# A change to a kernel

A Trainium2 kernel in raw Bass. Each change is traced through the code before it is run; then its result is given, and at the end why.

## The inputs

From the reference program:

~~~python
D_MODEL = 1024
BATCH = 1
SEQ = 512
DEPTH = 1
DEC_BATCH = 8
DEC_SEQ = 1
PAST_LEN = 1024
PAGE_SIZE = 128
MIX_WIDTH = D_MODEL
MLA_WIDTH = D_MODEL // 2
POOL_WIDTH = MIX_WIDTH - MLA_WIDTH
MLA_HEADS = 4
V_HEAD = MLA_WIDTH // MLA_HEADS
QK_NOPE = 128
QK_ROPE = 64
Q_LORA = 384
KV_LORA = 256
MLA_SCALE = (QK_NOPE + QK_ROPE) ** -0.5
Q_BLOCK = 128
POOL_WINDOWS = (2, 4, 8, 16)
POOL_GROUPS = len(POOL_WINDOWS)
POOL_GROUP_W = POOL_WIDTH // POOL_GROUPS
POOL_STATE = max(POOL_WINDOWS) - 1
N_MEM = 256
MEM_HEADS = 4
MEM_HEAD_DIM = D_MODEL // MEM_HEADS
MEM_SCALE = MEM_HEAD_DIM ** -0.5
D_FF = -(-8 * D_MODEL // (3 * 256)) * 256
IN_WIDTH = Q_LORA + KV_LORA + QK_ROPE + POOL_WIDTH
ROPE_THETA = 10000.0
EPS = 1e-6
kernel_name = "hymba_mla_pool_memxattn_step"
~~~

The reference program's inputs, by name, type and shape:

~~~text
x_prompt: float32 [1, 512, 1024]
x_sample: float32 [8, 1, 1024]
mem_prompt: float32 [1, 256, 1024]
cache_kv_latent: float32 [1, 80, 128, 256]
cache_k_rope: float32 [1, 80, 128, 64]
cache_pool: float32 [1, 8, 15, 512]
cache_mem_k: float32 [1, 8, 256, 4, 256]
cache_mem_v: float32 [1, 8, 256, 4, 256]
page_table: int32 [8, 8]
norm_mix: float32 [1, 1024]
w_in: float32 [1, 1024, 1216]
q_norm: float32 [1, 384]
w_uq: float32 [1, 384, 768]
kv_norm: float32 [1, 256]
w_uk: float32 [1, 256, 4, 128]
w_uv: float32 [1, 256, 4, 128]
w_pool: float32 [1, 4, 128, 128]
pool_scale: float32 [1, 512]
w_out: float32 [1, 1024, 1024]
norm_x: float32 [1, 1024]
mem_norm: float32 [1, 1024]
w_xq: float32 [1, 1024, 1024]
w_mk: float32 [1, 1024, 1024]
w_mv: float32 [1, 1024, 1024]
w_xo: float32 [1, 1024, 1024]
norm_ffn: float32 [1, 1024]
w_gate: float32 [1, 1024, 2816]
w_up: float32 [1, 1024, 2816]
w_down: float32 [1, 2816, 1024]
norm_final: float32 [1024]
~~~

## The kernel

This version passes the check below. Parts that the changes do not touch are left out, as marked.

~~~python
from contextlib import ExitStack
import numpy as np
import concourse.bass as bass
from concourse import mybir
F32 = mybir.dt.float32
F32R = mybir.dt.float32r
I32 = mybir.dt.int32
ALU = mybir.AluOpType
ACT = mybir.ActivationFunctionType
AX = mybir.AxisListType.X
P = 128
D = 1024
KD = D // P
TP = 512
NB = 8
T = TP + NB
TH = T // 2
HALF = [(0, TH), (TH, T)]
PROMPT = [(0, TH), (TH, TP)]
NH = 4
QL, KVL, RP, PW = 384, 256, 64, 512
NOPE = 128
QH = NOPE + RP
KQ = QL // P
PAGE, NPG = 128, 8
NPHYS = 80
TPP = PAGE * NPG // P
NMEM = 256
MD = 256
FF = 2816
NF = FF // P
WINDOWS = (2, 4, 8, 16)
NST = 15
EPS = 1e-6
MLA_SCALE = float(QH) ** -0.5
MEM_SCALE = float(MD) ** -0.5
BIG = -3.0e38
G_MIX, G_X, G_FFN, G_FIN, G_MEM, G_PS, G_Q, G_KV = 0, 8, 16, 24, 32, 40, 44, 47
NG = 49
NC_CONST = 3 * P + 2 * T + 4 * 16
RAW, SPL = 2, 3
RING = 6
S_IN = 0
S_UQ = S_IN + 10
S_POOL = S_UQ + 3
S_UV = S_POOL + 1
S_OUT = S_UV + 1
S_MK = S_OUT + KD
S_MV = S_MK + KD
S_XQ = S_MV + KD
S_XO = S_XQ + KD
S_FFN = S_XO + KD
S_DOWN = S_FFN + 2 * NF
DPART = [(0, 8), (8, 16), (16, 22)]
NSLOT = S_DOWN + 3 * KD
class Order:
    def __init__(self, keys):
        self.at = {k: n for n, k in enumerate(keys)}
        assert len(self.at) == len(keys)
    def __getitem__(self, key):
        return self.at[key]
def units():
    return [(h, i) for h in range(NH) for i in range(4)]
# ... lines 64 to 219 left out
ROOTS = ["n1", "nq", "nkv", "mem", "nx", "nf", "nz"]
def in_value(m, f):
    if m < 3:
        return ("cq", m, f)
    if m < 5:
        return ("ckv", m - 3, f)
    return ("krx", f) if m == 5 else ("up", m - 6, f)
BY_LOW = ("wuk", "py", "ql", "pt", "uv", "pv", "uvs", "mt", "cpt", "cpv")
BY_VALUE = {
# ... lines 229 to 234 left out
def build(nc, a, consts, outs):
    (y_p, y_s, o_kvp, o_krp, o_poolp, o_mk, o_mv, o_kvs, o_krs, o_pools) = outs
    BANK, VAL, SPLIT = Order(bank_order()), Order(val_order()), Order(split_order())
    ctx = ExitStack()
    with ctx:
        base = -(-nc.sbuf_base // 64) * 64
        RB = T * 4
        where = {"at": base}
        def take(n):
            at = where["at"]
            where["at"] = at + -(-n // 32) * 32
            assert where["at"] <= nc.sbuf_usable_end, where["at"]
            return at
        def at(name, shape, dt, offset):
            return nc.alloc_sbuf_tensor_at(name, [P] + shape, dt, offset=offset)
        def keep(name, shape, dt=F32):
            return at(name, shape, dt, take(4 * int(np.prod(shape))))
        xT = keep("xT", [KD, T])
# ... lines 253 to 255 left out
        ident = keep("ident", [P])
        perm = keep("perm", [P])
        mask = keep("mask", [P])
        rcnt = keep("rcnt", [4, 16])
        ones = keep("ones", [P])
        gT = keep("gT", [64])
        rstd = keep("rstd", [T])
# ... lines 263 to 270 left out
        cols = keep("cols", [8, NB, NH])
        diag = keep("diag", [NB * NH])
        osv = keep("osv", [2, NH, NB])
        ps_ = keep("ps_", [4, NB])
        page_ids = keep("page_ids", [NB * NPG], I32)
        b0 = take(16 * RB)
        B_hi = at("B_hi", [KD, T], F32R, b0)
        B_lo = at("B_lo", [KD, T], F32R, b0 + KD * RB)
# ... lines 279 to 281 left out
        g0 = where["at"]
# ... lines 283 to 285 left out
        rope_s = keep("rope_s", [T])
        cT = keep("cT", [2, T])
        kr = keep("kr", [T])
        cT_hi = keep("cT_hi", [2, TP], F32R)
        cT_lo = keep("cT_lo", [2, TP], F32R)
        kr_hi = keep("kr_hi", [TP], F32R)
        kr_lo = keep("kr_lo", [TP], F32R)
        cn_hi = keep("cn_hi", [4, KVL], F32R)
        cn_lo = keep("cn_lo", [4, KVL], F32R)
        wuk_hi = keep("wuk_hi", [NH, KVL], F32R)
        wuk_lo = keep("wuk_lo", [NH, KVL], F32R)
        cp_T = at("cp_T", [4, NB * NST], F32, a0 + 4 * RB)
        o_cq = take(6 * RB)
        cqg_hi = at("cqg_hi", [3, T], F32R, o_cq)
        cqg_lo = at("cqg_lo", [3, T], F32R, o_cq + 3 * RB)
        PT_hi = at("PT_hi", [4, TP], F32R, o_cq)
        prob = at("prob", [2, TP], F32, o_cq + 4 * TP * 4)
        o_ring = take(20480)
        c_ring = at("c_ring", [2, TPP, KVL], F32, o_ring)
        r_ring = at("r_ring", [2, TPP, RP], F32, o_ring + 16384)
        x_nat = at("x_nat", [5, D], F32, o_ring)
        up = at("up", [4, NST + T], F32, o_ring)
        ws1 = at("ws1", [NST + T], F32, o_ring + 8576)
        ws2 = at("ws2", [NST + T], F32, o_ring + 10720)
        pm = at("pm", [T], F32, o_ring + 12864)
# ... lines 311 to 317 left out
        o_b1, o_b2, o_b3 = b0, b0 + 4 * RB, b0 + 12 * RB
# ... lines 319 to 330 left out
        smp_nat = at("smp_nat", [KVL + RP], F32, o_b3 + 5120)
        us_nat = at("us_nat", [PW], F32, g0)
        ut_nat = at("ut_nat", [PW], F32, g0 + RB)
        cTs = at("cTs", [2, 2, TPP, P], F32, b0)
        rTs = at("rTs", [2, TPP // 2, P], F32, b0 + 16384)
        Dm = at("Dm", [NB, TPP, NH], F32, b0 + 20480)
        Pm = at("Pm", [NB, TPP, NH], F32, b0 + 21504)
# ... lines 338 to 374 left out
        ps = ctx.enter_context(nc.psum_tensor("ps", [P, 8, 512], F32))
        accS, accO = ps[:, 6], ps[:, 7]
        def sem(name):
            return ctx.enter_context(nc.semaphore(name))
# ... lines 379 to 384 left out
        hi, lo = sem("hi"), sem("lo")
# ... lines 386 to 388 left out
        consts_in, gains_in, x_in, wuk_in, cp_in, rope_in, ids_in, mem_in = (
            sem(n) for n in ("consts_in", "gains_in", "x_in", "wuk_in", "cp_in", "rope_in", "ids_in", "mem_in"))
        ones_set, pads_set = sem("ones_set"), sem("pads_set")
        winsum = sem("winsum")
        c_in = [sem(f"c_in{i}") for i in range(2)]
        c_used = [sem(f"c_used{i}") for i in range(2)]
        kv_in = [sem(f"kv_in{i}") for i in range(K3)]
        v_used = sem("v_used")
        mem_sq = sem("mem_sq")
# ... lines 398 to 400 left out
        stored = sem("stored")
        kv_st = sem("kv_st")
        y_st = [sem(f"y_st{i}") for i in range(2)]
        def gain(row):
            return gT[:, row:row + 1]
        def full(eng, key):
            n = BANK[key]
            eng.wait_ge(bank_full[n % RING], n // RING + 1)
            return ps[:, n % RING]
        own_frees = [0] * RING
        free_count = {}
        for n, key in enumerate(bank_order()):
            if key[0] not in BY_LOW and key[0] not in BY_VALUE:
                own_frees[n % RING] += 1
                free_count[key] = own_frees[n % RING]
        def freed(eng, key):
            if key[0] in BY_LOW:
                eng.wait_ge(lo, SPLIT[key] + 1)
            elif key[0] in BY_VALUE:
                eng.wait_ge(val, VAL[BY_VALUE[key[0]](*key[1:])] + 1)
            else:
                eng.wait_ge(bank_free[BANK[key] % RING], free_count[key])
        def frees(ins, key):
            assert key in free_count
            ins.then_inc(bank_free[BANK[key] % RING], 1)
        w_in, w_uq, w_uv = a["w_in"][0], a["w_uq"][0], a["w_uv"][0]
        def columns(w, c0, k0=0, k1=KD, n=P):
            return w[k0 * P:k1 * P, c0:c0 + n].rearrange("(k p) n -> p k n", p=P)
        slots = []
        def slot(k, n, parts):
            slots.append((k, n, parts))
# ... lines 432 to 480 left out
        def pieces(s):
            n = slots[s][0] * slots[s][1]
            return [(0, n // 2), (n // 2, n)]
        def w(s, k, c0=0, n=P):
            o = k * slots[s][1] + c0
            return whi[:, s % SPL, o:o + n], wlo[:, s % SPL, o:o + n]
        block = ctx.enter_context(nc.Block())
        @block.sync
        def _(sp):
            def load_w(s):
                if s >= RAW:
                    sp.wait_ge(w_lo, 2 * (s - RAW + 1))
                k, n, parts = slots[s]
                view = wraw[:, s % RAW, 0:k * n].rearrange("p (k n) -> p k n", k=k)
                for c0, width, src in parts:
                    sp.dma_start(view[:, :, c0:c0 + width], src).then_inc(w_loaded[s % RAW], 16)
            c = 0
            for t, n in ((ident, P), (perm, P), (mask, P)):
                sp.dma_start(t[:, :], consts[:, c:c + n]).then_inc(consts_in, 16)
                c += n
            row = 0
            for name, n in (("norm_mix", 8), ("norm_x", 8), ("norm_ffn", 8), ("norm_final", 8), ("mem_norm", 8),
                            ("pool_scale", 4), ("q_norm", 3), ("kv_norm", 2)):
                g = a[name] if name == "norm_final" else a[name][0]
                sp.dma_start(gains[row:row + n, :], g.rearrange("(c p) -> c p", p=P)).then_inc(gains_in, 16)
                row += n
            sp.dma_start(x_nat[0:NB, 4, :], a["x_sample"].rearrange("b t d -> (b t) d")).then_inc(x_in, 16)
# ... lines 508 to 512 left out
            sp.dma_start(cp_nat[0:NB * NST, :], a["cache_pool"][0].rearrange("b t c -> (b t) c")).then_inc(cp_in, 16)
            sp.dma_start(rope_c[:, :], consts[:, c:c + T]).then_inc(rope_in, 16)
            sp.dma_start(rope_s[:, :], consts[:, c + T:c + 2 * T]).then_inc(rope_in, 16)
            sp.dma_start(rcnt[:, :, :], consts[:, c + 2 * T:].rearrange("p (g n) -> p g n", g=4)).then_inc(rope_in, 16)
            sp.dma_start(page_ids[0:1, :], a["page_table"].rearrange("(o b) i -> o (b i)", o=1)).then_inc(ids_in, 16)
            sp.dma_start(o_pools[0, :, 0:NST - 1, :], a["cache_pool"][0, :, 1:NST, :]).then_inc(stored, 16)
            for s in range(2, S_OUT + 3):
                load_w(s)
            kv_pages = a["cache_kv_latent"][0].rearrange("n (p j) r -> n p j r", j=TPP)
            kr_pages = a["cache_k_rope"][0].rearrange("n (p j) r -> n p j r", j=TPP)
            sp.wait_ge(ids_in, 16)
            sp.wait_ge(lo, SPLIT["pm", 3] + 1)
            full(sp, ("ut",))
            for keys in (True, False):
                with sp.Fori(0, NB // 2) as it:
                    for u in range(2):
                        sp.wait_ge(c_used[u], it + (0 if keys else NB // 2))
                        for i in range(NPG):
                            page = sp.value_load(page_ids[0:1, bass.ds(it * 2 * NPG + (u * NPG + i), 1)],
                                                 min_val=0, max_val=NPHYS - 1)
                            rows = slice(16 * i, 16 * i + 16)
                            sp.dma_start(c_ring[rows, u, :, :],
                                         kv_pages[bass.ds(page, 1)].rearrange("o p j r -> (o p) j r")).then_inc(c_in[u], 16)
                            if keys:
                                sp.dma_start(r_ring[rows, u, :, :],
                                             kr_pages[bass.ds(page, 1)].rearrange("o p j r -> (o p) j r")).then_inc(c_in[u], 16)
            sp.wait_ge(lo, SPLIT["uvs",] + 1)
            for t in range(2):
                sp.dma_start(m_nat[:, t, :], a["mem_prompt"][0, t * P:(t + 1) * P, :]).then_inc(mem_in, 16)
# ... lines 542 to 544 left out
            for n in range(2 * NB):
# ... lines 546 to 549 left out
                src = a["cache_mem_k" if n < NB else "cache_mem_v"][0, n % NB]
                sp.dma_start(kv_ring[:, n % K3, :, :], src.rearrange("(p m) h d -> p m (h d)", m=2)).then_inc(kv_in[n % K3], 16)
            for s in range(S_XO + 2, NSLOT):
                load_w(s)
            sp.wait_ge(stored, 16 * 7)
            sp.wait_ge(kv_st, 32)
            sp.wait_ge(y_st[0], 48)
            sp.wait_ge(y_st[1], 32)
        @block.gpsimd
        def _(gp):
            steps, done = [0], [0]
            def step(ins):
                steps[0] += 1
                ins.then_inc(gp_step, 1)
                gp.wait_ge(gp_step, steps[0])
            gp.memset(ones[:, :], 1.0).then_inc(ones_set, 1)
            gp.wait_ge(ones_set, 1)
            def squares(norm, src, chunks, at_):
                prev = {"n1": None, "nq": "n1", "nkv": "nq", "nx": "nkv", "nf": "nx", "nz": "nf"}[norm]
                for c in range(chunks):
                    for f in (0, 1):
                        if norm == "n1":
                            gp.wait_ge(val, VAL["x1", c] + 1 if f == 0 else VAL["xs1",] + 1)
                        else:
                            gp.wait_ge(val, VAL[src, c, f] + 1)
                        if c == 0 and prev:
                            full(gp, ("ssq", prev, f))
                        c0, c1 = HALF[f]
                        x = at_(c)[:, c0:c1]
                        if c == 0:
                            step(gp.tensor_tensor(acc[:, c0:c1], x, x, ALU.mult))
                        else:
                            step(gp.tensor_tensor(sq[:, :], x, x, ALU.mult))
                            ins = gp.tensor_tensor(acc[:, c0:c1], acc[:, c0:c1], sq[:, :], ALU.add)
                            if c == chunks - 1:
                                ins.then_inc(sums, 1)
                                done[0] += 1
                                gp.wait_ge(sums, done[0])
                            else:
                                step(ins)
            squares("n1", "x1", KD, lambda c: xT[:, c, :])
            full(gp, ("in", 0, 0))
            gp.memset(up[:, :, 0:NST], 0.0).then_inc(pads_set, 1)
            gp.wait_ge(pads_set, 1)
            squares("nq", "cq", 3, lambda c: cq[:, c, :])
            squares("nkv", "ckv", 2, lambda c: cT[:, c, :])
            full(gp, ("in", 9, 1))
            for i, t in enumerate((qr_hi, qr_lo)):
                for h in range(NH):
                    r0 = RP * (1 - h % 2)
                    gp.memset(t[r0:r0 + RP, h, :].bitcast(F32), 0.0).then_inc(pads_set, 1)
                    gp.wait_ge(pads_set, NH * i + h + 2)
            for g in range(4):
                gp.wait_ge(val, VAL["up", g, 1] + 1)
                if g:
                    gp.wait_ge(val, VAL["pm", g - 1] + 1)
                src = up[:, g, :]
                n = NST + T
                for lvl in range(g + 1):
# ... lines 609 to 611 left out
                    if lvl == g:
                        ins.then_inc(winsum, 1)
                        gp.wait_ge(winsum, g + 1)
                    else:
                        step(ins)
                    src = dst
            squares("nx", "xo1", KD, lambda c: xT[:, c, :])
            squares("nf", "xo2", KD, lambda c: xT[:, c, :])
            squares("nz", "xo3", KD, lambda c: xT[:, c, :])
        @block.scalar
        def _(act):
            splits = [0]
            def split_w(s):
                if s >= NSLOT:
                    return
                act.wait_ge(w_loaded[s % RAW], landed[s])
                if s >= SPL:
                    used(act, s - SPL)
                for c0, c1 in pieces(s):
                    act.activation(whi[:, s % SPL, c0:c1], wraw[:, s % RAW, c0:c1], ACT.Copy).then_inc(w_hi, 1)
            def high(key, dst, src, scale=1.0):
                assert SPLIT[key] == splits[0], key
                splits[0] += 1
                act.activation(dst, src, ACT.Copy, scale=scale).then_inc(hi, 1)
            def after(key):
                act.wait_ge(val, VAL[key] + 1)
            def stage(key, dst, src):
                frees(act.activation(dst, src, ACT.Copy), key)
            def roots(norm, t):
                after(("ms", norm) if norm == "mem" else ("ms", norm, 1))
                act.activation(t, t, ACT.Sqrt).then_inc(root, 1)
# ... lines 643 to 701 left out
            for t in range(4):
                freed(act, ("ct", t))
                high(("cn", t), cn_hi[:, t, :], c_nat[:, t, :])
            act.dma_start(o_kvp[0, 0].rearrange("(t p) r -> p t r", p=P), c_nat[:, :, :]).then_inc(stored, 16)
            freed(act, ("kt",))
            act.dma_start(o_krp[0, 0].rearrange("(t p) r -> p t r", p=P), kr_nat[:, :, :]).then_inc(stored, 16)
            freed(act, ("smp",))
            act.dma_start(o_kvs[0].rearrange("b t r -> (b t) r"), smp_nat[0:NB, 0:KVL]).then_inc(stored, 16)
            act.dma_start(o_krs[0].rearrange("b t r -> (b t) r"), smp_nat[0:NB, KVL:KVL + RP]).then_inc(stored, 16)
            freed(act, ("us",))
            act.dma_start(o_pools[0, :, NST - 1, :], us_nat[0:NB, :]).then_inc(stored, 16)
            freed(act, ("ut",))
            act.dma_start(o_poolp[0, 0], ut_nat[0:NST, :]).then_inc(stored, 16)
            for r in (0, 1):
                high(("ql", 0, r), ql_hi[:, r, :], full(act, ("ql", 0, r)))
            split_w(S_UV + 2)
            us = units()
            def exps(n):
                h, i = us[n]
                b = full(act, ("s", h, i))
                after(("negm", h, i))
                frees(act.activation(prob[:, n % 2, 0:(i + 1) * P], b[:, 0:(i + 1) * P], ACT.Exp,
                                     bias=stat[:, 1, n % 2:n % 2 + 1], scale=MLA_SCALE,
                                     accum_out=stat[:, 2, n % 2:n % 2 + 1]), ("s", h, i))
# ... lines 726 to 746 left out
            after(("dif",))
            act.activation(Pm[:, :, :, :], Dm[:, :, :, :], ACT.Exp, scale=MLA_SCALE).then_inc(s_exp, 1)
            act.activation(cols[:, 5], cols[:, 4], ACT.Exp, scale=MLA_SCALE).then_inc(s_exp, 1)
            after(("osum",))
            high(("osum",), ols_hi[:, :, :, :], osv[:, :, :, :])
# ... lines 752 to 798 left out
            def cexps(h):
                after(("cnegm", h))
                for ip in (0, 1):
                    b = full(act, ("cs", h, ip))
                    for i in (0, 1):
                        c = 2 * ip + i
                        ins = act.activation(Pc[:, h % 2, ip, i, :], b[:, i * NMEM:(i + 1) * NMEM], ACT.Exp,
                                             bias=cstat[:, 1, h % 2, c:c + 1], scale=MEM_SCALE,
                                             accum_out=cstat[:, 2, h % 2, c:c + 1])
                    frees(ins, ("cs", h, ip))
# ... lines 809 to 852 left out
        def _(dve):
            steps, splits, vals = [0], [0], [0]
            def step(ins):
                steps[0] += 1
                ins.then_inc(dve_step, 1)
                dve.wait_ge(dve_step, steps[0])
            def value(key, ins):
                assert VAL[key] == vals[0], key
                vals[0] += 1
                ins.then_inc(val, 1)
            def own(key):
                dve.wait_ge(val, VAL[key] + 1)
            def settle():
                dve.wait_ge(val, vals[0])
                if splits[0]:
                    dve.wait_ge(lo, splits[0])
            def rest(dst, src, high, g=None):
                if g is None:
                    return dve.tensor_tensor(dst, src, high.bitcast(F32), ALU.subtract)
                return dve.scalar_tensor_tensor(dst, src, g, high.bitcast(F32), ALU.mult, ALU.subtract)
            def low(key, dst, src, high, g=None):
                assert SPLIT[key] == splits[0], key
                splits[0] += 1
                dve.wait_ge(hi, SPLIT[key] + 1)
                rest(dst, src, high, g).then_inc(lo, 1)
            def split_w(s):
                if s >= NSLOT:
                    return
                for i, (c0, c1) in enumerate(pieces(s)):
                    dve.wait_ge(w_hi, 2 * s + i + 1)
                    rest(wlo[:, s % SPL, c0:c1], wraw[:, s % RAW, c0:c1], whi[:, s % SPL, c0:c1]).then_inc(w_lo, 1)
            def inverse_rms(norm, width, dst):
                for f, (c0, c1) in enumerate(HALF):
                    b = full(dve, ("ssq", norm, f))
                    value(("ms", norm, f), dve.tensor_scalar(dst[:, c0:c1], b[:, 0:TH], 1.0 / width, EPS, ALU.mult, ALU.add))
                dve.wait_ge(root, ROOTS.index(norm) + 1)
                step(dve.reciprocal(dst[:, :], dst[:, :]))
            def add_residual(key, out_key, m, f):
                c0, c1 = HALF[f]
                b = full(dve, key)
                settle()
                ins = dve.tensor_tensor(xT[:, m, c0:c1], b[:, 0:TH], xT[:, m, c0:c1], ALU.add)
                value(out_key, ins)
            def scaled(key, dst, r, f, out_key):
                c0, c1 = HALF[f]
                b = full(dve, key)
                settle()
                ins = dve.tensor_tensor(dst, b[:, 0:TH], r[:, c0:c1], ALU.mult)
                value(out_key, ins)
# ... lines 902 to 913 left out
            low(("x1", KD - 1), B_lo[:, KD - 1, 0:TP], xT[:, KD - 1, 0:TP], B_hi[:, KD - 1, 0:TP], gain(G_MIX + KD - 1))
            dve.wait_ge(hi, SPLIT["xs1",] + 1)
            for c in range(KD - 1):
                rest(B_lo[:, c, TP:T], xT[:, c, TP:T], B_hi[:, c, TP:T], gain(G_MIX + c))
# ... lines 918 to 924 left out
            def rope(x, dst, rot_key, f, out_key):
                c0, c1 = HALF[f]
                b = full(dve, rot_key)
                settle()
                dve.tensor_tensor(tmp[:, 0, :], x[:, c0:c1], rope_c[:, c0:c1], ALU.mult)
                frees(dve.tensor_tensor(tmp[:, 1, :], b[:, 0:TH], rope_s[:, c0:c1], ALU.mult), rot_key)
                freed(dve, rot_key)
                value(out_key, dve.tensor_tensor(dst[:, c0:c1], tmp[:, 0, :], tmp[:, 1, :], ALU.add))
            for m in range(10):
# ... lines 934 to 949 left out
                if m == 6:
                    dve.wait_ge(rope_in, 48)
                    for f, (c0, c1) in enumerate(PROMPT):
                        rope(krx, kr, ("rotk", f), f, ("kr", f))
# ... lines 954 to 990 left out
                value(("pm", g), dve.scalar_tensor_tensor(pm[:, TP:T], ps_[:, 0, :], 1.0 / win, x[:, TP:T], ALU.mult, ALU.subtract))
                low(("pm", g), pm_lo[g][:, :], pm[:, :], pm_hi[g][:, :])
            split_w(S_POOL + 2)
            for g in range(4):
# ... lines 995 to 997 left out
                if g < 2:
# ... lines 999 to 1004 left out
                    for f, (c0, c1) in enumerate(HALF):
                        dve.wait_ge(hi, SPLIT["qr", g, f] + 1)
                        rest(qr_lo[0:RP, 2 * g, c0:c1], qx[0:RP, g, c0:c1], qr_hi[0:RP, 2 * g, c0:c1])
                        low(("qr", g, f), qr_lo[RP:P, 2 * g + 1, c0:c1], qx[RP:P, g, c0:c1], qr_hi[RP:P, 2 * g + 1, c0:c1])
# ... lines 1009 to 1012 left out
            own(("qls",))
            def over_heads(x):
                return x.unsqueeze(2).to_broadcast([P, NB, NH])
            dve.tensor_tensor(cols[:, 0], qls[:, 0].rearrange("p h b -> p b h"), over_heads(cT[:, 0, TP:T]), ALU.mult)
            dve.tensor_tensor(cols[:, 1], qls[:, 1].rearrange("p h b -> p b h"), over_heads(cT[:, 1, TP:T]), ALU.mult)
            step(dve.tensor_tensor(cols[:, 2], qrs[:, :, 0, :], over_heads(kr[:, TP:T]), ALU.mult))
            step(dve.tensor_tensor(cols[:, 0], cols[:, 0], cols[:, 1], ALU.add))
            value(("sprod",), dve.tensor_tensor(cols[:, 0], cols[:, 0], cols[:, 2], ALU.add))
            for r in (0, 1):
                low(("ql", 0, r), ql_lo[:, r, :], full(dve, ("ql", 0, r)), ql_hi[:, r, :])
            split_w(S_UV + 2)
            us = units()
            def maxes(n):
                h, i = us[n]
                b = full(dve, ("s", h, i))
                settle()
                step(dve.tensor_tensor(b[:, i * P:(i + 1) * P], b[:, i * P:(i + 1) * P], mask[:, :], ALU.add))
                step(dve.reduce_max(stat[:, 0, n % 2:n % 2 + 1], b[:, 0:(i + 1) * P], AX))
                value(("negm", h, i), dve.tensor_scalar(stat[:, 1, n % 2:n % 2 + 1], stat[:, 0, n % 2:n % 2 + 1],
                                                        -MLA_SCALE, None, ALU.mult))
            maxes(0)
            dve.wait_ge(stored, 16 * 7)
            for n, (h, i) in enumerate(us):
                if n + 1 < len(us):
# ... lines 1037 to 1054 left out
                    frees(dve.tensor_copy(cols[:, 1].rearrange("p b h -> p (b h)"), full(dve, ("snew",))[:, 0:NB * NH]), ("snew",))
            low(("uv", NH - 1), A_lo[:, NH - 1, 0:TP], full(dve, ("uv", NH - 1)), A_hi[:, NH - 1, 0:TP])
            for b in range(NB):
                for k in (2, 3):
                    frees(dve.tensor_copy(cTs[:, b % 2, 1, 4 * (k - 2):4 * (k - 2) + 4, :],
                                          full(dve, ("tb", b, k)).rearrange("p (j t) -> p j t", j=4)), ("tb", b, k))
            for u in (0, 1):
                dve.wait_ge(c_used[u], NB // 2)
            def column_max(S, n, mxt, mxb, mx_key, diag_key):
                value(mx_key, dve.tensor_reduce(cols[:, 3], S.rearrange("p b j h -> p b h j"), AX, ALU.max))
                b = full(dve, mxt)
                ins = dve.reduce_max(cols[0:NB * NH, 2].rearrange("p b h -> p (b h)")[:, 0:1], b[0:NB * NH, 0:P], AX)
                frees(ins, mxt)
                freed(dve, mxt)
                value(diag_key, dve.tensor_scalar(diag[0:NB * NH, :], ident[0:NB * NH, 0:NB * NH],
                                                  cols[0:NB * NH, 2].rearrange("p b h -> p (b h)")[:, 0:1], None, ALU.mult))
                b = full(dve, mxb)
                frees(dve.tensor_copy(cols[:, 3].rearrange("p b h -> p (b h)"), b[:, 0:NB * NH]), mxb)
                freed(dve, mxb)
            def inner(x, n):
                return x.unsqueeze(2).to_broadcast([P, NB, n, NH])
            S = accS[:, 0:NB * TPP * NH].rearrange("p (b j h) -> p b j h", b=NB, j=TPP)
# ... lines 1077 to 1090 left out
            value(("pnorm",), dve.tensor_tensor(Pm[:, :, :, :], Pm[:, :, :, :], inner(cols[:, 7], TPP), ALU.mult))
            own(("pnorm",))
            for r in (0, 1):
                step(dve.tensor_tensor(osv[:, r].rearrange("p h b -> p b h"), cols[:, 5], over_heads(cT[:, r, TP:T]), ALU.mult))
            for u in (0, 1):
                dve.wait_ge(c_used[u], NB)
            O = accO[:, 0:2 * NB * NH].rearrange("p (r b h) -> p r h b", r=2, b=NB)
            for r in (0, 1):
                ins = dve.tensor_tensor(osv[:, r], O[:, r], osv[:, r], ALU.add)
# ... lines 1100 to 1105 left out
            for m in range(KD):
# ... lines 1107 to 1111 left out
                if m == 1:
# ... lines 1113 to 1118 left out
                    for k in range(4):
                        b = full(dve, ("mt", k))
                        dve.wait_ge(hi, SPLIT["mt", k] + 1)
                        rest(mT_lo[:, 2 * k, :], b[:, 0:NMEM], mT_hi[:, 2 * k, :], gain(G_MEM + 2 * k))
                        low(("mt", k), mT_lo[:, 2 * k + 1, :], b[:, NMEM:2 * NMEM], mT_hi[:, 2 * k + 1, :],
                            gain(G_MEM + 2 * k + 1))
            def rows(n):
                if n >= 4:
                    c = slice((n % 4) * 2 * P, (n % 4 + 1) * 2 * P)
                    low(("mn", n), mvn_lo[:, :, c], kv_nat[:, :, c], mvn_hi[:, :, c])
# ... lines 1129 to 1147 left out
            def cmaxes(h):
                for ip in (0, 1):
                    b = full(dve, ("cs", h, ip)).rearrange("p (i m) -> p i m", i=2)
                    step(dve.reduce_max(cstat[:, 0, h % 2, 2 * ip:2 * ip + 2], b, AX))
                value(("cnegm", h), dve.tensor_scalar(cstat[:, 1, h % 2, :], cstat[:, 0, h % 2, :], -MEM_SCALE, None, ALU.mult))
# ... lines 1153 to 1225 left out
        def _(pe):
            uses, order = [0], bank_order()
            def out(key):
                n = BANK[key]
                assert n == uses[0], key
                uses[0] += 1
                if n >= RING:
                    freed(pe, order[n - RING])
                return ps[:, n % RING]
            def filled(ins, key):
                ins.then_inc(bank_full[BANK[key] % RING], 1)
            def after(key):
                pe.wait_ge(val, VAL[key] + 1)
            def split(key):
                pe.wait_ge(lo, SPLIT[key] + 1)
            def weights(s):
                pe.wait_ge(w_lo, 2 * (s + 1))
            def mm3(dst, left, right, first, last):
                pe.matmul(dst, left[0], right[0], start=first, stop=False)
                pe.matmul(dst, left[0], right[1], start=False, stop=False)
                return pe.matmul(dst, left[1], right[0], start=False, stop=last)
            def tile(key, s, rights, c0=0, n=TH, chunks=None):
                b = out(key)
                for k, right in enumerate(rights):
                    ins = mm3(b[:, 0:n], w(s, k, c0), right, k == 0, k == len(rights) - 1)
                filled(ins, key)
                return ins
            def sum_squares(norm, order):
                for f, (c0, c1) in enumerate(HALF):
                    pe.wait_ge(sums, 2 * order + f + 1)
                    key = ("ssq", norm, f)
                    filled(pe.matmul(out(key)[:, 0:TH], ones[:, :], acc[:, c0:c1], start=True, stop=True), key)
# ... lines 1258 to 1346 left out
            def latent_queries(h):
                for r in (0, 1):
                    filled(mm3(out(("ql", h, r)), (wuk_hi[:, h, r * P:(r + 1) * P], wuk_lo[:, h, r * P:(r + 1) * P]),
                               (A_hi[:, h, 0:TP], A_lo[:, h, 0:TP]), True, True), ("ql", h, r))
            def scores(h, i):
                q, n = slice(i * P, (i + 1) * P), (i + 1) * P
                b = out(("s", h, i))[:, 0:n]
                split(("ql", h, 1))
                for r in (0, 1):
                    mm3(b, (ql_hi[:, r, q], ql_lo[:, r, q]), (cT_hi[:, r, 0:n], cT_lo[:, r, 0:n]), r == 0, False)
                filled(mm3(b, (qr_hi[:, h, q], qr_lo[:, h, q]), (kr_hi[:, 0:n], kr_lo[:, 0:n]), False, True), ("s", h, i))
            def values(h):
                split(("pt", h, 3))
                for r in (0, 1):
                    b = out(("pv", h, r))
                    for j in range(4):
                        ins = mm3(b[:, j * P:TP], (cn_hi[:, j, r * P:(r + 1) * P], cn_lo[:, j, r * P:(r + 1) * P]),
                                  (PT_hi[:, j, j * P:TP], PT_lo[:, j, j * P:TP]), j == 0, j == 3)
                    filled(ins, ("pv", h, r))
            def up_values(h):
                split(("pv", h, 1))
                b = out(("uv", h))
                for r in (0, 1):
                    ins = mm3(b, w(S_UV, r, h * P), (ol_hi[:, r, :], ol_lo[:, r, :]), r == 0, r == 1)
                filled(ins, ("uv", h))
# ... lines 1372 to 1392 left out
                    values(h)
            up_values(NH - 1)
            def turn(b):
                u = b % 2
                pe.wait_ge(c_in[u], 16 * 2 * NPG * (b // 2 + 1))
                for k in range(4):
                    r, j0 = k // 2, 4 * (k % 2)
                    dst = out(("tb", b, k))
                    for j in range(4):
                        ins = pe.transpose(dst[:, j * P:(j + 1) * P], c_ring[:, u, j0 + j, r * P:(r + 1) * P], ident[:, :])
                    filled(ins, ("tb", b, k))
                dst = out(("tb", b, 4))
                for j in range(4):
                    ins = pe.transpose(dst[:, j * P:(j + 1) * P],
                                       r_ring[:, u, 2 * j:2 * j + 2, :].rearrange("p a r -> p (a r)"), ident[:, :])
                filled(ins, ("tb", b, 4))
            def past_scores(b):
                u = b % 2
                for k in range(5):
                    freed(pe, ("tb", b, k))
                for j in range(TPP):
                    c = (b * TPP + j) * NH
                    for r in (0, 1):
                        pe.matmul(accS[:, c:c + NH], cTs[:, u, r, j, :], qls[:, r, :, b],
                                  start=(b == 0 and j == 0 and r == 0), stop=False, skip_group_check=True)
                    if j % 2:
                        c -= NH
                        ins = pe.matmul(accS[:, c:c + 2 * NH], rTs[:, u, j // 2, :],
                                        qrs[:, b, :, :].rearrange("p a h -> p (a h)"),
                                        start=False, stop=(b == NB - 1 and j == TPP - 1), skip_group_check=True)
                ins.then_inc(c_used[u], 1)
            turn(0)
            for b in range(NB):
                if b + 1 < NB:
                    turn(b + 1)
                past_scores(b)
            def softmax_sums(mxt, mx, mxb, dg, tot, total):
                b = out(mxt)
                after(mx)
                filled(pe.transpose(b[0:NB * NH, 0:P], cols[:, 3].rearrange("p b h -> p (b h)"), ident[:, :]), mxt)
                b = out(mxb)
                after(dg)
                filled(pe.matmul(b[:, 0:NB * NH], ones[0:NB * NH, :], diag[0:NB * NH, :], start=True, stop=True), mxb)
                b = out(tot)
                after(total)
                filled(pe.matmul(b[:, 0:NB * NH], ones[:, :], cols[:, 6].rearrange("p b h -> p (b h)"), start=True, stop=True), tot)
            softmax_sums(("mxt",), ("mx",), ("mxb",), ("diag",), ("tot",), ("sum",))
            after(("pnorm",))
            for b in range(NB):
                u = b % 2
                pe.wait_ge(c_in[u], 16 * 2 * NPG * (NB // 2) + 16 * NPG * (b // 2 + 1))
                for r in (0, 1):
                    c = (r * NB + b) * NH
                    for j in range(TPP):
                        ins = pe.matmul(accO[:, c:c + NH], c_ring[:, u, j, r * P:(r + 1) * P], Pm[:, b, j, :],
                                        start=(b == 0 and r == 0 and j == 0), stop=(b == NB - 1 and r == 1 and j == TPP - 1),
                                        skip_group_check=True)
                ins.then_inc(c_used[u], 1)
            split(("osum",))
            b = out(("uvs",))
            for h in range(NH):
# ... lines 1454 to 1457 left out
            A = lambda c0, c1: [(A_hi[:, k, c0:c1], A_lo[:, k, c0:c1]) for k in range(KD)]
            B = lambda c0, c1: [(B_hi[:, k, c0:c1], B_lo[:, k, c0:c1]) for k in range(KD)]
            for m in range(KD):
# ... lines 1461 to 1463 left out
                if m == 1:
                    after(("memn",))
                    for k in range(4):
# ... lines 1467 to 1471 left out
                        filled(ins, ("mt", k))
            def rows(n):
                b = out(("mn", n))
                for i in (0, 1):
                    freed(pe, ("mm", 2 * n + i))
                    for t in (0, 1):
                        ins = pe.transpose(b[:, (2 * t + i) * P:(2 * t + i + 1) * P],
                                           kv_T[:, (2 * n + i) % 4, t * P:(t + 1) * P], ident[:, :])
                filled(ins, ("mn", n))
# ... lines 1481 to 1500 left out
            def mem_scores(h):
                for ip in (0, 1):
                    b = out(("cs", h, ip))
                    for i in (0, 1):
                        q = slice((2 * ip + i) * P, (2 * ip + i + 1) * P)
                        for dc in (0, 1):
                            c = 2 * h + dc
                            ins = mm3(b[:, i * NMEM:(i + 1) * NMEM], (q_hi[:, c, q], q_lo[:, c, q]),
                                      (mkT_hi[:, c, :], mkT_lo[:, c, :]), dc == 0, dc == 1)
                    filled(ins, ("cs", h, ip))
            def spread(b):
                for k in (0, 1):
                    freed(pe, ("qt", k))
                    key = ("qb", b, k)
                    filled(pe.matmul(out(key), ident[0:NB, b:b + 1].to_broadcast([NB, P]), q_nat[0:NB, k * 512:(k + 1) * 512],
                                     start=True, stop=True), key)
# ... lines 1517 to 1591 left out
_INS = ["x_prompt", "x_sample", "mem_prompt", "cache_kv_latent", "cache_k_rope", "cache_pool", "cache_mem_k",
# ... lines 1593 to 1595 left out
_OUTS = [(1, TP, D), (NB, 1, D), (1, 1, TP, KVL), (1, 1, TP, RP), (1, 1, NST, PW), (1, 1, NMEM, NH, MD),
         (1, 1, NMEM, NH, MD), (1, NB, 1, KVL), (1, NB, 1, RP), (1, NB, NST, PW)]
def constants():
    f = np.float32
    perm = np.zeros((P, P), f)
# ... lines 1601 to 1603 left out
    mask = np.where(k <= q, f(0), f(BIG))
# ... lines 1605 to 1608 left out
    cos, sin = np.cos(ang).astype(f), np.sin(ang).astype(f)
    rcnt = np.ones((4, 16), f)
    for g, win in enumerate(WINDOWS):
        rcnt[g] = f(1) / np.minimum(win, np.arange(16) + 1).astype(f)
    rcnt = np.broadcast_to(rcnt.reshape(1, 64), (P, 64))
    return np.ascontiguousarray(np.concatenate(
        [np.eye(P, dtype=f), perm, mask, np.concatenate([cos] * 4), np.concatenate([-sin, sin] * 2), rcnt], 1, dtype=f))
def kernel(**inputs):
    import concourse.bacc as _bacc
    from concourse.bass_utils import run_bass_kernel_spmd as _run
    nc = _bacc.Bacc("TRN2", target_bir_lowering=False, num_devices=1)
    arrays, aps = {}, {}
    for name in _INS:
        x = np.ascontiguousarray(inputs[name])
        arrays[f"in_{name}_dram"] = x
        aps[name] = nc.dram_tensor(f"in_{name}_dram", x.shape, mybir.dt.from_np(x.dtype), kind="ExternalInput").ap()
    table = constants()
    arrays["in_consts_dram"] = table
    consts = nc.dram_tensor("in_consts_dram", table.shape, F32, kind="ExternalInput").ap()
    outs = [nc.dram_tensor(f"out_{i}_dram", shape, F32, kind="ExternalOutput").ap() for i, shape in enumerate(_OUTS)]
    build(nc, aps, consts, outs)
    r = _run(nc, [arrays], core_ids=[0])
    return tuple(r.results[0][f"out_{i}_dram"] for i in range(len(_OUTS)))
~~~

## The check

Each version is built for the chip and then run in the instruction-level simulator with its race detector on. The run must end, and the outputs must be finite and agree with the reference within bounds. A version can fail by a data race, a semaphore race, a deadlock, NaN or inf, wrong values, a read of memory that it has not written, or a refusal by the build. The simulator fills memory that was never written with NaN and refuses most reads of bytes that still belong to an earlier tile.

## Change 1, to the kernel above

~~~diff
--- before.py
+++ after.py
@@ -5,6 +5,7 @@
 F32 = mybir.dt.float32
 F32R = mybir.dt.float32r
 I32 = mybir.dt.int32
+U32 = mybir.dt.uint32
 ALU = mybir.AluOpType
 ACT = mybir.ActivationFunctionType
 AX = mybir.AxisListType.X
@@ -37,7 +38,7 @@
 BIG = -3.0e38
 G_MIX, G_X, G_FFN, G_FIN, G_MEM, G_PS, G_Q, G_KV = 0, 8, 16, 24, 32, 40, 44, 47
 NG = 49
-NC_CONST = 3 * P + 2 * T + 4 * 16
+NC_CONST = 3 * P + 2 * T + 4 * 16 + 1
 RAW, SPL = 2, 3
 RING = 6
 S_IN = 0
@@ -256,7 +257,9 @@
         ident = keep("ident", [P])
         perm = keep("perm", [P])
         mask = keep("mask", [P])
-        rcnt = keep("rcnt", [4, 16])
+        small = keep("small", [4 * 16 + 1])
+        rcnt = small[:, 0:4 * 16].rearrange("p (g n) -> p g n", g=4)
+        row_in_page = small[:, 4 * 16:]
         ones = keep("ones", [P])
         gT = keep("gT", [64])
         rstd = keep("rstd", [T])
@@ -272,7 +275,9 @@
         diag = keep("diag", [NB * NH])
         osv = keep("osv", [2, NH, NB])
         ps_ = keep("ps_", [4, NB])
-        page_ids = keep("page_ids", [NB * NPG], I32)
+        page_ids = keep("page_ids", [NB], I32)
+        row_ids = keep("row_ids", [NB], U32)
+        own_c = keep("own_c", [2, NB])
         b0 = take(16 * RB)
         B_hi = at("B_hi", [KD, T], F32R, b0)
         B_lo = at("B_lo", [KD, T], F32R, b0 + KD * RB)
@@ -286,12 +291,15 @@
         rope_s = keep("rope_s", [T])
         cT = keep("cT", [2, T])
         kr = keep("kr", [T])
+        o_keys = where["at"]
         cT_hi = keep("cT_hi", [2, TP], F32R)
         cT_lo = keep("cT_lo", [2, TP], F32R)
         kr_hi = keep("kr_hi", [TP], F32R)
         kr_lo = keep("kr_lo", [TP], F32R)
+        o_cn = where["at"]
         cn_hi = keep("cn_hi", [4, KVL], F32R)
         cn_lo = keep("cn_lo", [4, KVL], F32R)
+        o_wuk = where["at"]
         wuk_hi = keep("wuk_hi", [NH, KVL], F32R)
         wuk_lo = keep("wuk_lo", [NH, KVL], F32R)
         cp_T = at("cp_T", [4, NB * NST], F32, a0 + 4 * RB)
@@ -301,8 +309,6 @@
         PT_hi = at("PT_hi", [4, TP], F32R, o_cq)
         prob = at("prob", [2, TP], F32, o_cq + 4 * TP * 4)
         o_ring = take(20480)
-        c_ring = at("c_ring", [2, TPP, KVL], F32, o_ring)
-        r_ring = at("r_ring", [2, TPP, RP], F32, o_ring + 16384)
         x_nat = at("x_nat", [5, D], F32, o_ring)
         up = at("up", [4, NST + T], F32, o_ring)
         ws1 = at("ws1", [NST + T], F32, o_ring + 8576)
@@ -331,6 +337,12 @@
         smp_nat = at("smp_nat", [KVL + RP], F32, o_b3 + 5120)
         us_nat = at("us_nat", [PW], F32, g0)
         ut_nat = at("ut_nat", [PW], F32, g0 + RB)
+        CB, RPB = TPP * KVL * 4, TPP * RP * 4
+        c_at = [o_ring, o_ring + CB, g0, o_wuk, o_keys, o_b3, o_cn, o_cq]
+        r_at = [o_ring + 2 * CB, o_ring + 2 * CB + RPB, g0 + CB, o_keys + CB, o_keys + CB + RPB, o_cq + CB,
+                o_cq + CB + RPB, o_ring + 2 * CB]
+        past_c = [at(f"past_c{b}", [TPP, KVL], F32, c_at[b]) for b in range(NB)]
+        past_r = [at(f"past_r{b}", [TPP, RP], F32, r_at[b]) for b in range(NB)]
         cTs = at("cTs", [2, 2, TPP, P], F32, b0)
         rTs = at("rTs", [2, TPP // 2, P], F32, b0 + 16384)
         Dm = at("Dm", [NB, TPP, NH], F32, b0 + 20480)
@@ -390,8 +402,11 @@
             sem(n) for n in ("consts_in", "gains_in", "x_in", "wuk_in", "cp_in", "rope_in", "ids_in", "mem_in"))
         ones_set, pads_set = sem("ones_set"), sem("pads_set")
         winsum = sem("winsum")
-        c_in = [sem(f"c_in{i}") for i in range(2)]
-        c_used = [sem(f"c_used{i}") for i in range(2)]
+        rows_known = sem("rows_known")
+        c_in = [sem(f"c_in{b}") for b in range(NB)]
+        own_set = sem("own_set")
+        past_scored = sem("past_scored")
+        past_mixed = sem("past_mixed")
         kv_in = [sem(f"kv_in{i}") for i in range(K3)]
         v_used = sem("v_used")
         mem_sq = sem("mem_sq")
@@ -513,29 +528,14 @@
             sp.dma_start(cp_nat[0:NB * NST, :], a["cache_pool"][0].rearrange("b t c -> (b t) c")).then_inc(cp_in, 16)
             sp.dma_start(rope_c[:, :], consts[:, c:c + T]).then_inc(rope_in, 16)
             sp.dma_start(rope_s[:, :], consts[:, c + T:c + 2 * T]).then_inc(rope_in, 16)
-            sp.dma_start(rcnt[:, :, :], consts[:, c + 2 * T:].rearrange("p (g n) -> p g n", g=4)).then_inc(rope_in, 16)
-            sp.dma_start(page_ids[0:1, :], a["page_table"].rearrange("(o b) i -> o (b i)", o=1)).then_inc(ids_in, 16)
+            sp.dma_start(small[:, :], consts[:, c + 2 * T:]).then_inc(rope_in, 16)
+            for i in range(NPG):
+                rows = slice(i * P // NPG, (i + 1) * P // NPG)
+                sp.dma_start(page_ids[rows, :], a["page_table"][:, i:i + 1].rearrange("b o -> o b")
+                             .to_broadcast([P // NPG, NB]), allow_slow_non_contiguous=True).then_inc(ids_in, 16)
             sp.dma_start(o_pools[0, :, 0:NST - 1, :], a["cache_pool"][0, :, 1:NST, :]).then_inc(stored, 16)
             for s in range(2, S_OUT + 3):
                 load_w(s)
-            kv_pages = a["cache_kv_latent"][0].rearrange("n (p j) r -> n p j r", j=TPP)
-            kr_pages = a["cache_k_rope"][0].rearrange("n (p j) r -> n p j r", j=TPP)
-            sp.wait_ge(ids_in, 16)
-            sp.wait_ge(lo, SPLIT["pm", 3] + 1)
-            full(sp, ("ut",))
-            for keys in (True, False):
-                with sp.Fori(0, NB // 2) as it:
-                    for u in range(2):
-                        sp.wait_ge(c_used[u], it + (0 if keys else NB // 2))
-                        for i in range(NPG):
-                            page = sp.value_load(page_ids[0:1, bass.ds(it * 2 * NPG + (u * NPG + i), 1)],
-                                                 min_val=0, max_val=NPHYS - 1)
-                            rows = slice(16 * i, 16 * i + 16)
-                            sp.dma_start(c_ring[rows, u, :, :],
-                                         kv_pages[bass.ds(page, 1)].rearrange("o p j r -> (o p) j r")).then_inc(c_in[u], 16)
-                            if keys:
-                                sp.dma_start(r_ring[rows, u, :, :],
-                                             kr_pages[bass.ds(page, 1)].rearrange("o p j r -> (o p) j r")).then_inc(c_in[u], 16)
             sp.wait_ge(lo, SPLIT["uvs",] + 1)
             for t in range(2):
                 sp.dma_start(m_nat[:, t, :], a["mem_prompt"][0, t * P:(t + 1) * P, :]).then_inc(mem_in, 16)
@@ -593,6 +593,11 @@
             gp.wait_ge(pads_set, 1)
             squares("nq", "cq", 3, lambda c: cq[:, c, :])
             squares("nkv", "ckv", 2, lambda c: cT[:, c, :])
+            gp.wait_ge(ids_in, 16 * NPG)
+            gp.wait_ge(rope_in, 16 * 3)
+            gp.tensor_scalar(row_ids[:, :], page_ids[:, :], float(PAGE // TPP), row_in_page[:, 0:1],
+                             ALU.mult, ALU.add).then_inc(rows_known, 1)
+            gp.wait_ge(rows_known, 1)
             full(gp, ("in", 9, 1))
             for i, t in enumerate((qr_hi, qr_lo)):
                 for h in range(NH):
@@ -615,6 +620,29 @@
                     else:
                         step(ins)
                     src = dst
+            c_rows = a["cache_kv_latent"][0].rearrange("n (p j) r -> (n p) (j r)", j=TPP)
+            r_rows = a["cache_k_rope"][0].rearrange("n (p j) r -> (n p) (j r)", j=TPP)
+            for b in range(NB):
+                if b == 0:
+                    gp.wait_ge(lo, SPLIT["pm", 3] + 1)
+                elif b == 2:
+                    gp.wait_ge(own_set, 1)
+                    gp.wait_ge(stored, 16 * 7)
+                    freed(gp, ("snew",))
+                elif b == 3:
+                    full(gp, ("ql", NH - 1, 1))
+                elif b == 4:
+                    full(gp, ("s", NH - 1, 3))
+                elif b == 5:
+                    full(gp, ("pv", NH - 1, 1))
+                if b == 3:
+                    full(gp, ("s", NH - 1, 3))
+                if b == NB - 1:
+                    full(gp, ("tb", 0, 4))
+                for dst, src in ((past_c[b], c_rows), (past_r[b], r_rows)):
+                    n = src.shape[1]
+                    gp.indirect_dma_start(dst.rearrange("p j r -> p (j r)") , None, src[:, :],
+                                          bass.IndirectOffsetOnAxis(row_ids[:, :][:, b:b + 1], 0)).then_inc(c_in[b], 16)
             squares("nx", "xo1", KD, lambda c: xT[:, c, :])
             squares("nf", "xo2", KD, lambda c: xT[:, c, :])
             squares("nz", "xo3", KD, lambda c: xT[:, c, :])
@@ -1018,6 +1046,7 @@
             step(dve.tensor_tensor(cols[:, 2], qrs[:, :, 0, :], over_heads(kr[:, TP:T]), ALU.mult))
             step(dve.tensor_tensor(cols[:, 0], cols[:, 0], cols[:, 1], ALU.add))
             value(("sprod",), dve.tensor_tensor(cols[:, 0], cols[:, 0], cols[:, 2], ALU.add))
+            dve.tensor_copy(own_c[:, :, :], cT[:, :, TP:T]).then_inc(own_set, 1)
             for r in (0, 1):
                 low(("ql", 0, r), ql_lo[:, r, :], full(dve, ("ql", 0, r)), ql_hi[:, r, :])
             split_w(S_UV + 2)
@@ -1058,8 +1087,7 @@
                 for k in (2, 3):
                     frees(dve.tensor_copy(cTs[:, b % 2, 1, 4 * (k - 2):4 * (k - 2) + 4, :],
                                           full(dve, ("tb", b, k)).rearrange("p (j t) -> p j t", j=4)), ("tb", b, k))
-            for u in (0, 1):
-                dve.wait_ge(c_used[u], NB // 2)
+            dve.wait_ge(past_scored, 1)
             def column_max(S, n, mxt, mxb, mx_key, diag_key):
                 value(mx_key, dve.tensor_reduce(cols[:, 3], S.rearrange("p b j h -> p b h j"), AX, ALU.max))
                 b = full(dve, mxt)
@@ -1091,9 +1119,8 @@
             value(("pnorm",), dve.tensor_tensor(Pm[:, :, :, :], Pm[:, :, :, :], inner(cols[:, 7], TPP), ALU.mult))
             own(("pnorm",))
             for r in (0, 1):
-                step(dve.tensor_tensor(osv[:, r].rearrange("p h b -> p b h"), cols[:, 5], over_heads(cT[:, r, TP:T]), ALU.mult))
-            for u in (0, 1):
-                dve.wait_ge(c_used[u], NB)
+                step(dve.tensor_tensor(osv[:, r].rearrange("p h b -> p b h"), cols[:, 5], over_heads(own_c[:, r, :]), ALU.mult))
+            dve.wait_ge(past_mixed, 1)
             O = accO[:, 0:2 * NB * NH].rearrange("p (r b h) -> p r h b", r=2, b=NB)
             for r in (0, 1):
                 ins = dve.tensor_tensor(osv[:, r], O[:, r], osv[:, r], ALU.add)
@@ -1393,18 +1420,17 @@
                     values(h)
             up_values(NH - 1)
             def turn(b):
-                u = b % 2
-                pe.wait_ge(c_in[u], 16 * 2 * NPG * (b // 2 + 1))
+                pe.wait_ge(c_in[b], 32)
                 for k in range(4):
                     r, j0 = k // 2, 4 * (k % 2)
                     dst = out(("tb", b, k))
                     for j in range(4):
-                        ins = pe.transpose(dst[:, j * P:(j + 1) * P], c_ring[:, u, j0 + j, r * P:(r + 1) * P], ident[:, :])
+                        ins = pe.transpose(dst[:, j * P:(j + 1) * P], past_c[b][:, j0 + j, r * P:(r + 1) * P], ident[:, :])
                     filled(ins, ("tb", b, k))
                 dst = out(("tb", b, 4))
                 for j in range(4):
                     ins = pe.transpose(dst[:, j * P:(j + 1) * P],
-                                       r_ring[:, u, 2 * j:2 * j + 2, :].rearrange("p a r -> p (a r)"), ident[:, :])
+                                       past_r[b][:, 2 * j:2 * j + 2, :].rearrange("p a r -> p (a r)"), ident[:, :])
                 filled(ins, ("tb", b, 4))
             def past_scores(b):
                 u = b % 2
@@ -1420,7 +1446,8 @@
                         ins = pe.matmul(accS[:, c:c + 2 * NH], rTs[:, u, j // 2, :],
                                         qrs[:, b, :, :].rearrange("p a h -> p (a h)"),
                                         start=False, stop=(b == NB - 1 and j == TPP - 1), skip_group_check=True)
-                ins.then_inc(c_used[u], 1)
+                if b == NB - 1:
+                    ins.then_inc(past_scored, 1)
             turn(0)
             for b in range(NB):
                 if b + 1 < NB:
@@ -1439,15 +1466,13 @@
             softmax_sums(("mxt",), ("mx",), ("mxb",), ("diag",), ("tot",), ("sum",))
             after(("pnorm",))
             for b in range(NB):
-                u = b % 2
-                pe.wait_ge(c_in[u], 16 * 2 * NPG * (NB // 2) + 16 * NPG * (b // 2 + 1))
                 for r in (0, 1):
                     c = (r * NB + b) * NH
                     for j in range(TPP):
-                        ins = pe.matmul(accO[:, c:c + NH], c_ring[:, u, j, r * P:(r + 1) * P], Pm[:, b, j, :],
+                        ins = pe.matmul(accO[:, c:c + NH], past_c[b][:, j, r * P:(r + 1) * P], Pm[:, b, j, :],
                                         start=(b == 0 and r == 0 and j == 0), stop=(b == NB - 1 and r == 1 and j == TPP - 1),
                                         skip_group_check=True)
-                ins.then_inc(c_used[u], 1)
+            ins.then_inc(past_mixed, 1)
             split(("osum",))
             b = out(("uvs",))
             for h in range(NH):
@@ -1611,8 +1636,9 @@
     for g, win in enumerate(WINDOWS):
         rcnt[g] = f(1) / np.minimum(win, np.arange(16) + 1).astype(f)
     rcnt = np.broadcast_to(rcnt.reshape(1, 64), (P, 64))
+    row = (np.arange(P) % (PAGE // TPP)).astype(f)[:, None]
     return np.ascontiguousarray(np.concatenate(
-        [np.eye(P, dtype=f), perm, mask, np.concatenate([cos] * 4), np.concatenate([-sin, sin] * 2), rcnt], 1, dtype=f))
+        [np.eye(P, dtype=f), perm, mask, np.concatenate([cos] * 4), np.concatenate([-sin, sin] * 2), rcnt, row], 1, dtype=f))
 def kernel(**inputs):
     import concourse.bacc as _bacc
     from concourse.bass_utils import run_bass_kernel_spmd as _run
~~~

### Trace

**Step 1. The hunks in order.**
- U32 is added and NC_CONST grows by 1. `rcnt` becomes a view of `small` [65], with `row_in_page` as column 64.
- `page_ids` shrinks to [NB]; `row_ids` and `own_c` are new.
- `o_keys`, `o_cn` and `o_wuk` are offset names. `c_ring`/`r_ring` go; `past_c[b]`/`past_r[b]` alias older regions.
- The `c_in`/`c_used` pairs become eight `c_in`, plus `rows_known`, `own_set`, `past_scored`, `past_mixed`.
- SP: `small` is loaded, eight DMAs fill `page_ids`, and the page loop goes with its three waits.
- GpSimd: computes `row_ids`, then issues sixteen gathers.
- VectorE: copies `own_c`; two waits are replaced.
- PE: `turn`, `past_scores` and the value matmuls use the new tiles. `constants` appends `row`.

**Step 2. Space and table.** `small` takes 288 bytes instead of 256, `page_ids` 32 instead of 256, `row_ids` 32, `own_c` 64. The sum is 32 - 224 + 32 + 64 = -96, so space shrinks. `consts[:, c + 2 * T:]` with c = 384 has 65 columns, as `small` does. `rope_in` still gets three DMAs, 48 in all.

**Step 3. Row indices.** DMA i writes partitions 16i to 16i+15 with entry i of all eight sequences. The total on `ids_in` is 8*16 = 128, and `gp.wait_ge(ids_in, 16 * NPG)` waits for 128. Row p gets page*16 + p%16, since PAGE//TPP = 16. In `"n (p j) r -> (n p) (j r)"` a page has 16 rows of 8 tokens. p=0 is row 0 of page 0, p=37 is row 5 of page 2, p=127 is row 15 of page 7. With 80 pages the largest value is 1279, exact in fp32. `row_in_page` is covered by `rope_in` 48. The operands are SBUF, legal for GpSimd, and `rows_known` is awaited before the gathers read `row_ids`. Values and layout agree with the old ring.

**Step 4. Do the eight tiles overlap each other?** CB = 8192, RPB = 2048.
- Ring, 20480 bytes: c0 0..8192, c1 8192..16384, r0 16384..18432, r1 18432..20480. r7 reuses r0.
- `o_keys`, 4096+4096+2048+2048 = 12288: c4 0..8192, r3 8192..10240, r4 10240..12288.
- `o_wuk` and `o_cn` are 8192 each: c3 and c6.
- `o_cq`, 12480: c7 0..8192, r5 and r6 up to 12288.
- `o_b3` = b0+24960: c5 ends at b0+33152, under 16*2080 = 33280. `Pm` ends at b0+22528.
- c2 and r2 take g0..g0+10240.

Only r0/r7 coincide. For b=7, `full(gp, ("tb", 0, 4))` waits until the last transpose of `past_r[0]` has completed. That overlap is ordered.

**Step 5. Old contents under b = 2 to 7.**
- b=2 covers g0, where `us_nat`/`ut_nat` lie and `cT` may lie. `stored` at 112 means all seven stores have landed: the early `o_pools` store and ScalarE's six. `own_set` follows the VectorE reads of `cT`, and `snew` must be freed. The later reader now uses `own_c`.
- b=3 writes `wuk` and `kr_hi`. `full(gp, ("ql", NH - 1, 1))` and `full(gp, ("s", NH - 1, 3))` stand before it.
- b=4 writes `cT_hi`, `cT_lo` and `kr_lo`, whose last score reader is `("s", 3, 3)`.
- b=5, 6 and 7 write `o_b3`, `prob`, `cn` and `PT_hi` after `("pv", 3, 1)` is full, hence after the last matmul reading `cn` and `PT`. The other names at `o_b3` (lines 319 to 330) are left out.

Every printed old reader here has a wait.

**Step 6. Old contents under b = 0 and 1.** The ring also holds `up` (0..8560), `ws1`, `ws2` and `pm` (12864..14944). The removed code had these two waits, among others, before its first write there:
`sp.wait_ge(lo, SPLIT["pm", 3] + 1)`
`full(sp, ("ut",))`

The new code at b == 0 has only `gp.wait_ge(lo, SPLIT["pm", 3] + 1)`, and b == 1 has none. Who else reads `up`? The window sums and the pm values do, and `lo` covers those. The bank `("ut",)` feeds `ut_nat[0:NST, :]`, which goes to `o_poolp`, the last 15 pool rows of the prompt. `("us",)` feeds the new sample row of `o_pools`. PSUM is written by TensorE here, so these banks are transposes of `up` made by PE; their lines are left out. The gather for b=0 overwrites bytes 0..8192 of `up`, and b=1 the rest.

**Step 7. Does something else order `ut` before the gathers?** GpSimd's earlier waits include:
- `full(gp, ("in", 9, 1))`: PE has finished the input projection. A `ut` transpose needs the evacuated `up` values, so it follows that point.
- `VAL["up", g, 1]` and `VAL["pm", g - 1]`: VectorE increments.
- `lo` for `("pm", 3)`: VectorE after ScalarE's high part.

pm is computed from `up`, window sums, `ps_` and `rcnt`, by GpSimd, VectorE and ScalarE. No printed operand of it comes from `ut`. A chain would exist if VectorE or ScalarE waited for the `ut` bank, or for a later PE increment, before pm 3. The printed ScalarE order places `freed(act, ("us",))` and `freed(act, ("ut",))` directly before the `ql` highs, well past the pm part. VectorE's copies may lie in lines 954 to 1012, and `bank_order` is left out, so the exact place is not shown.

The `stored` wait, which would cover `ut` through its store, comes only at b == 2, after both ring gathers have been issued. The Trainium skill's overview page says engines run independently and meet only through semaphores. On the printed lines, PE reading `up` and the gather writing it have no such meeting.

**Step 8. The semaphores that replace the ring.** Each `c_in[b]` gets 16 + 16 and `turn` waits for 32, the full count of both DMAs, as the DMA page requires. `past_scored` and `past_mixed` are incremented once each, by the last matmul. The Trainium skill states that matmuls complete in program order, so the last covers the others. `cTs` halves are refilled from `tb` of b+2, filled after `past_scores(b)` on PE. The value matmuls run after `turn` on the same engine has waited for `c_in`.

**Step 9. Deadlock?** b=2 to 6 wait for events of the unit loop, which precedes `turn(0)` on PE. b=7 needs `tb 0 4`, which needs only `c_in[0]`. PE reaches `turn(7)` later. GpSimd's "nx" squares are needed only after attention. No cycle appears.

**Step 10. `own_c`.** The VectorE copy increments `own_set`, and VectorE itself does not wait on it. Its read of `own_c` comes after many later VectorE instructions whose increments were awaited, `pnorm` among them. Those awaited increments of later VectorE instructions cover the copy.

**Step 11. Weighing.** One fault stands: the gathers for b=0 and 1 overwrite `up` with no printed order after the PE transposes behind `("us",)` and `("ut",)`. The dropped `full(..., ("ut",))` was the printed line that gave it. It would be met before anything later. The remaining doubt is whether an unprinted ScalarE or VectorE line ties `ut` in before pm 3. The forecast is a data race.

Verdict before the run: it fails with a data race (chance of passing: 27 in 100).

### Result

The version failed with a data race.

~~~text
RaceCondition: Single-core race (core 0)
READ(up_97) without proper synchronization with prior op WRITE(past_c0_128) that updates c_in0 to 16, but this READ only waited on c_in0 >= 0. The prior op is SDMA packets on SWDGE queue 0 (qPoolDynamic) engines 0,1,2,3,4,5,6,7,8,9,10,11,12,13,14,15 (#0 on engine 0).
Prior Instruction I-681 :  PL DMACopy out=[dt.float32@past_c0_128_set:[[2048, 128], [1, 2048]]] in=[dt.float32@in_cache_kv_latent_dram_set:[[2048, 1280], [1, 2048]], dt.uint32@row_ids_73_set:[[8, 128], [1, 1]], R[Pool_last_index_679]] queue=qPoolDynamic mode=Copy oob_is_err=True cce_op=AluOpType.bypass single_packet=False ant_dge_precooked=False  update:S[c_in0]+=16
Current Instruction I-5758 :  PE Matmult wait:S[bank_free1]>=3 out=[dt.float32@ps_set+512:[[4096, 8], [1, 128]]] in=[dt.float32@ident_53_set:[[128, 128], [1, 128]], dt.float32@up_97_set+527:[[2140, 128], [1, 8]]] start_tensor_calc=True stop_tensor_calc=True is_transpose=True tile_size=(128, 32) tile_position=(0, 0) 
~~~

## Trying a fix

Steps 6, 7 and 11 found it: `past_c0_128` is the first gather, and the `up_97` read at column 527 = 15 + 512, eight wide, is likely the `("us",)` transpose. The gather needs the dropped `full(..., ("ut",))`, now on GpSimd before b == 0; queue order covers b == 1.

~~~diff
--- before.py
+++ after.py
@@ -626,4 +626,5 @@
                 if b == 0:
                     gp.wait_ge(lo, SPLIT["pm", 3] + 1)
+                    full(gp, ("ut",))
                 elif b == 2:
                     gp.wait_ge(own_set, 1)
~~~

The passing kernel guarded the same ring bytes with these two waits, so both transposes of `up` should precede both ring gathers. PE increments `bank_full` in order, and no count or space changes. A cycle is unlikely, since PE needs no later GpSimd work to reach `ut`. The larger risk is a hidden fault at b == 5, where unprinted tiles at `o_b3` may still be read after `("pv", 3, 1)`. A pass is more likely than not. Chance of passing: 80 in 100.

The patched version passed the check.

The run confirms the missing order: with `full(gp, ("ut",))` the check passes, though the patched version was not run on a chip. It cures the fault by holding the gathers until PE has filled the `ut` bank. All sixteen gathers stay on GpSimd, and by queue order the added wait stands before every one of them. Naming the `("us",)` transpose is a likely reading that rests on left-out lines, as is the order of the two banks. The fault feared at `o_b3` did not show in this run.

## Why change 1 failed

What protected these bytes before the change was the SP queue, which ran `full(sp, ("ut",))` ahead of its first ring write. The remaining `lo` wait covers the pooling arithmetic, not PE's transposes.

The added wait rests on the rule of the Trainium skill's TensorE page that matmuls complete in program order. One wait on the `ut` bank therefore covers every earlier transpose; that `us` precedes `ut` is not printed.

The fault is real on a chip too: nothing holds the gather back until PE has read `up`, so cache rows could reach `o_pools`.

The trace in hindsight. The forecast was right. Steps 6 and 7 decided it, and they hold.

Step 9 is incomplete in "b=2 to 6 wait for events of the unit loop": b == 2 also waits for `own_set` and the seven `stored` increments, which come before that loop, and b == 6 waits only by queue order. Its no-cycle conclusion stands, as the patched version ran to its end. Step 1 is false in naming `past_scores` among the users of the new tiles: it still reads `cTs` and `rTs`, and only its increment changed. Step 1 also miscounts the waits that go with the page loop: three stand in front of it, and the one on `c_used` inside it goes too.

Steps 6 and 7 rested on left-out lines for the transposes of `up` and their place in `bank_order`. The message confirms a PE transpose reading `up`, unordered with the gather. Step 11's doubt, that a hidden VectorE or ScalarE line closes it, is settled. For the other regions of step 5 the check reported no fault in the patched version.

To carry over. When a load moves to another queue and its old loop is removed, list each wait in front of the old loop and check that the new writes are still ordered, by a wait of their own or through an earlier one, after every earlier use of the aliased bytes, PE transposes for outputs included.
